# A change to a kernel

A Trainium2 kernel in raw Bass. Each change is traced through the code before it is run; then its result is given, and at the end why.

## The inputs

From the reference program:

~~~python
D_MODEL = 1024
BATCH = 1
SEQ = 1024
DEPTH = 2
EXPAND = 2
MIX_WIDTH = EXPAND * D_MODEL
HG_WIDTH = MIX_WIDTH // 2
HG_HEAD_DIM = 128
HG_HEADS = HG_WIDTH // HG_HEAD_DIM
HG_CHUNK = 64
ATT_WIDTH = MIX_WIDTH - HG_WIDTH
ATT_HEAD_DIM = 64
ATT_HEADS = ATT_WIDTH // ATT_HEAD_DIM
ATT_KV_HEADS = max(1, ATT_HEADS // 8)
ATT_GROUP = ATT_HEADS // ATT_KV_HEADS
KV_WIDTH = ATT_KV_HEADS * ATT_HEAD_DIM
WINDOW = 128
ATT_BLOCK = 128
ATT_SCALE = 1.0 / math.sqrt(ATT_HEAD_DIM)
ROPE_THETA = 10000.0
NORM_EPS = 1e-6
NEG_INF = -1e30
LB_FLOOR = 1e-20
SPLIT_SIZES = (HG_WIDTH, HG_WIDTH, HG_WIDTH, HG_WIDTH, ATT_WIDTH, KV_WIDTH, KV_WIDTH, ATT_WIDTH)
IN_WIDTH = int(sum(SPLIT_SIZES))
SPLIT_POINTS = tuple(int(v) for v in np.cumsum(SPLIT_SIZES)[:-1])
MIX_WIDTH_2 = D_MODEL
FOURIER_WIDTH = MIX_WIDTH_2 // 2
ATTN_WIDTH = MIX_WIDTH_2 - FOURIER_WIDTH
N_FOURIER_GROUPS = 4
FOURIER_GROUP_DIM = FOURIER_WIDTH // N_FOURIER_GROUPS
N_ATTN_HEADS = 4
ROT_DIM = HEAD_DIM // 4
def setup_inputs(seed=0):
    out = dict(first_inputs(seed))
    for name, value in second_inputs(seed + 1).items():
        if name != "x":
            out[name + "_2"] = value
    return out
def setup_inputs(seed=0):
    import zlib
    import numpy as np
    out = dict(_drawn_inputs(seed))
    spreads = {}
    factors = {'lb_param': 7.05,
     'sinks': 5.858,
     'norm_gain_2': 4.693,
     'q_norm_gain_2': 8.0,
     'k_norm_gain_2': 8.0,
     'lambda_q1_2': 8.0,
     'lambda_q2_2': 2.694,
     'lambda_k2_2': 6.113,
     'subln_gain_2': 8.0}
    for name, (base, spread) in spreads.items():
        noise = np.random.default_rng([zlib.crc32(name.encode()), seed]).standard_normal(out[name].shape)
        drawn = base * np.exp(spread * noise) if base else spread * noise
        out[name] = jnp.asarray(drawn.astype(out[name].dtype))
    for name, factor in factors.items():
        out[name] = (out[name] * factor).astype(out[name].dtype)
    return out
~~~

## The kernel

This version passes the check below. Parts that the changes do not touch are left out, as marked.

~~~python
import math
from contextlib import ExitStack
import numpy as np
import concourse.bass as bass
import concourse.mybir as mybir
F32 = mybir.dt.float32
F32R = mybir.dt.float32r
I32 = mybir.dt.int32
ACT = mybir.ActivationFunctionType
ALU = mybir.AluOpType
AX_X = mybir.AxisListType.X
P = 128
D = 1024
DT = D // P
S = 1024
ST = S // P
META = 16
T2 = S + META
DEPTH = 2
# ... lines 20 to 28 left out
WIDE = [64, 32]
# ... lines 30 to 41 left out
def constants():
# ... lines 43 to 62 left out
    half = 32
    inv = 10000.0 ** (-np.arange(half, dtype=np.float32) / half)
    ang = np.arange(S, dtype=np.float32)[None, :] * inv.astype(np.float32)[:, None]
    rope = np.zeros((P, 2, S), np.float32)
# ... lines 67 to 70 left out
class Count:
    def __init__(self, sem):
        self.sem, self.base, self.n = sem, 0, 0
    def enter(self, i, name):
        per_turn = TURNS[name]
        outer = (self.base, self.n, per_turn, name)
        self.base, self.n = self.base + self.n + i * per_turn, 0
        return outer
    def leave(self, outer, turns):
        base, n, per_turn, name = outer
        assert self.n == per_turn, ("TURNS", name, self.n)
        self.base, self.n = base, n + turns * per_turn
# ... lines 83 to 92 left out
xt_in0 xt_in1 xt_in2 xt_in3 xt_in4 xt_in5 xt_in6 xt_in7 std_ready xstd_ready xn_ready tr_ready hi_ready lo_ready hw_free res_out
xm_in mstd_ready xm_ready metat_ready meta_ready
w_in0 w_in1 w_in2 w_in3 w_split proj_ready proj_free
lnf_ready bb_ready dd_ready ee_ready kx_ready sd_ready at_ready ki_ready u_ready st_ready
o_ready sq_ready sum_ready rs_ready
# ... lines 98 to 104 stand in the diff
I_HEAD = 8 * HEADS
I_PAIR0 = I_HEAD + 6 + 2
I_A = I_PAIR0 + 4 * PAIRS - 2
# ... lines 108 to 130 left out
NK2 = [(i * P, min(P, T2 - i * P)) for i in range(9)]
NF = T2 // 2 + 1
# ... lines 133 to 136 left out
W_O2 = (3 * P, 3 * P, 2 * P + META)
# ... lines 138 to 159 left out
def block_of(n):
    return (META + (n - 1) * P, P) if n else (0, META)
# ... lines 162 to 168 left out
def step_items2(t):
    h, i = divmod(t, NB2)
# ... lines 171 to 177 left out
def lump2_of(t):
    h, i = divmod(t - 4, NB2)
# ... lines 180 to 189 left out
def constants2():
# ... lines 191 to 195 left out
    ang = np.arange(T2, dtype=np.float32)[None, :] * inv.astype(np.float32)[:, None]
# ... lines 197 to 206 left out
def build(nc, x, w_in, w_out, g_pre, g_post, lb_param, g_head, sinks, meta, norm_gain2, w_in2, w_fourier, q_gain2, k_gain2,
          lambda_q1, lambda_k1, lambda_q2, lambda_k2, subln_gain, w_out2, consts, lvl_mask, rope_tab, lam_tab, rope2_tab, dft, out):
    ctx = ExitStack()
    with ctx:
# ... lines 211 to 224 left out
        gpre = sb("gpre", [P, DT])
# ... lines 226 to 233 left out
        H = sb("H", [P, 2, DT * T2], F32R)
# ... lines 235 to 250 left out
        with ExitStack() as sA:
# ... lines 252 to 266 left out
            with ExitStack() as s2:
                catA = sb("catA", [P, PAIRS, S], F32, s2)
                KRAW, VRAW, QRAW = catA[:, 2, :], catA[:, 4, :], catA[:, 6, :]
                with ExitStack() as s3:
                    ropet = sb("ropet", [P, 2, S], F32, s3)
                    RQ = sb("RQ", [P, S], F32, s3)
                    KD = sb("KD", [P, 2, S], F32, s3)
                    VT = sb("VT", [P, ST, P], F32, s3)
                    QR = sb("QR", [P, 2, S], F32, s3)
# ... lines 276 to 278 left out
                    EZ = sb("EZ", [P, S], F32, s3)
# ... lines 280 to 287 left out
                XMA = Y0[0:META, 0:2, :].rearrange("p a b -> p (a b)")
                JMA = Y0[0:META, 2:4, :].rearrange("p a b -> p (a b)")
                MTA = Y0[:, 3, 0:DT * META]
        with ExitStack() as sB:
            with ExitStack() as s7:
                ST1 = sb("ST1", [JP, JT * NFP], F32, s7)
            KM = sb("KM", [P, 2, 2, T2], F32R, sB)
# ... lines 295 to 299 left out
            with ExitStack() as s8:
                QN = sb("QN", [P, 2, T2], F32, s8)
                VT2 = sb("VT2", [P, T2], F32, s8)
                sqo = sb("sqo", [P, 3 * P], F32, s8)
                rso = sb("rso", [P, 3 * P], F32, s8)
            with ExitStack() as s9:
                raw2 = sb("raw2", [P, 2, T2], F32, s9)
            under = sb("under", [P, DT * ST * P - 4 * T2], F32, sB)
            GB = sb("GB", [P, 2, T2], F32, sB)
            sb("to_line2", [P, 96], F32, sB)
            with ExitStack() as s7:
                UT = sb("UT", [P, 2, T2], F32, s7)
# ... lines 312 to 319 left out
            with ExitStack() as s8:
                QH = sb("QH", [P, 2, T2], F32R, s8)
                sb("to_line3", [P, 96], F32, s8)
                QL = sb("QL", [P, 2, T2], F32R, s8)
                VK = sb("VK", [P, 9, P], F32, s8)
                SR = sb("SR", [P, 2, T2], F32, s8)
                SQ, RT = SR[:, 0, :], SR[:, 1, :]
                CB = SR[:, :, :].rearrange("p c t -> p (c t)")[:, 0:2 * (CT2 - 1) * P].rearrange("p (s k t) -> p s k t", s=2, k=CT2 - 1)
                rope2 = sb("rope2", [P, 2, T2], F32, s8)
                SP = sb("SP", [P, 2, 2, T2], F32, s8)
                A2T = sb("A2T", [P, 9, 3 * P], F32, s8)
                st2 = sb("st2", [P, 2, 16], F32, s8)
            with ExitStack() as s9:
# ... lines 333 to 336 left out
                XMB = sb("XMB", [META, D], F32, s9)
                JMB = sb("JMB", [META, D], F32, s9)
                MTB = sb("MTB", [P, DT * META], F32, s9)
# ... lines 340 to 347 left out
        def bank(i, n=512):
            return psum[i][:, 0:n]
        def cc(col, n=P):
            return cst[:, col:col + n]
        def fence(eng, phase, but):
            for name in ("ph_act", "ph_dve", "ph_pool", "ph_pe"):
                if name != but:
                    eng.wait_ge(g(name), phase.value)
        def end_phase(eng, phase, name):
            phase.n += 1
# ... lines 358 to 360 left out
            eng.sem_inc(g("steps"), 1)
        def wide_blocks(tile, hs):
            first = 0 if hs == WIDE[0] else P // 2
# ... lines 364 to 369 stand in the diff
            return psum[4] if h == HEADS2 - 1 and ch == 2 else psum[ITEM2[("o", h, ch)] % 2]
        def x_tile(n, m):
            return (XT if X_SLOT[n] == 2 else XB[:, X_SLOT[n], :])[0:m, :]
# ... lines 373 to 383 left out
        def _(sp):
# ... lines 385 to 395 left out
            with sp.Fori(0, DEPTH) as L:
                with sp.Fori(0, HEADS) as h:
# ... lines 398 to 407 left out
                def rotate_queries(p, half):
# ... lines 409 to 414 left out
                    t = slice(512 * half, 512 * half + 512)
# ... lines 416 to 437 left out
                for dh in range(2):
                    with sp.Fori(0, CT // 2) as t:
# ... lines 440 to 449 left out
            with sp.Fori(0, DEPTH) as L:
                with sp.Fori(0, GROUPS) as gr:
# ... lines 452 to 540 left out
        def _(pool):
            own = Count(g("pool_chain"))
            link = chain(pool, own)
            phase = Count(None)
# ... lines 545 to 577 left out
            pool.dma_start(xres[META:T2, :], x[0]).then_inc(g("xres_in"), 16)
            pool.dma_start(xres[0:META, :], meta).then_inc(g("xres_in"), 16)
            with pool.Fori(0, DEPTH) as L:
                o_own = own.enter(L, "pool_A")
                o_ph = phase.enter(L, "phases_A")
# ... lines 583 to 685 left out
                for s in range(2):
                    pool.dma_start(XT2[:, s, :], xres[META + s * P:META + s * P + P, :]).then_inc(g(f"x_in{s % 2}"), 16)
# ... lines 688 to 697 left out
                for s in range(ST):
                    pool.wait_ge(g("xo_ready"), L * ST + s + 1)
                    apart(pool)
                    pool.dma_start(xres[META + s * P:META + s * P + P, :], XT2[:, s % 2, :]).then_inc(g("x_out"), 16)
# ... lines 702 to 705 left out
                    if s + 2 < ST:
                        pool.wait_ge(g("xn_ready"), (L + 1) * ST + s + 1)
                        apart(pool)
                        pool.dma_start(XT2[:, s % 2, :], xres[META + (s + 2) * P:META + (s + 2) * P + P, :]).then_inc(g(f"x_in{s % 2}"), 16)
                        if s == 1:
                            pool.dma_start(XMA, xres[0:META, :]).then_inc(g("xm_in"), 16)
# ... lines 712 to 714 left out
            with pool.Fori(0, DEPTH) as L:
                o_own = own.enter(L, "pool_B")
                o_ph = phase.enter(L, "phases_B")
# ... lines 718 to 757 left out
                def rows(n):
                    return xres[META + (n - 1) * P:META + n * P, :] if n else xres[0:META, :]
                def come(n):
                    pool.dma_start(x_tile(n, block_of(n)[1]), rows(n)).then_inc(g(f"bx_in{X_SLOT[n]}"), 16)
                def store(n):
                    if n:
                        pool.dma_start(out[0, n * P - P:n * P, :], x_tile(n, P)).then_inc(g("bx_out"), 16)
                    pool.dma_start(rows(n), x_tile(n, block_of(n)[1])).then_inc(g("bx_out"), 16)
# ... lines 766 to 781 left out
                WH2 = H[:, 0, 0:CT2 * D].rearrange("p (t e) -> p t e", t=CT2)
                WL2 = H[:, 1, 0:CT2 * D].rearrange("p (t e) -> p t e", t=CT2)
# ... lines 784 to 812 left out
                own.leave(o_own, DEPTH)
                phase.leave(o_ph, DEPTH)
        @block.tensor
        def _(pe):
            phase = Count(None)
            ident = cc(C_ID)
            pe.wait_ge(g("id_in"), 16)
            def turn(l, u, bk):
                half, d = divmod(u, DT)
                for s in range(4):
                    last = nc.tensor.transpose(psum[bk][:, s * P:s * P + P], XN[:, d, half * 4 + s, :], ident)
# ... lines 824 to 826 left out
            def turn_meta(l, bk, xm):
                pe.wait_ge(g("xm_ready"), l + 1)
                apart(pe)
                for d in range(DT):
                    last = nc.tensor.transpose(psum[bk][:, d * META:d * META + META], xm[:, d * P:d * P + P], ident[0:META, 0:META])
# ... lines 832 to 837 left out
            with pe.Fori(0, DEPTH) as L:
                o_ph = phase.enter(L, "phases_A")
                i0 = L * I_A
                def project(e, slot, item, half, k0=0, k1=DT, bk=None, new=False, beside=False):
# ... lines 842 to 844 left out
                    for k in range(k0, k1):
                        if beside and k < 4:
                            fresh(L, DT + k)
# ... lines 848 to 854 stand in the diff
                    if k1 == DT:
                        last.then_inc(g("proj_ready"), 1)
                e0 = 4 * HEADS
                def last_project(c):
                    k = LAST_KS * c
                    while k < LAST_KS * c + LAST_KS:
                        m, k0 = divmod(k, DT)
# ... lines 862 to 871 left out
                def head(h, par, nxt, first=False):
                    hh = L * HEADS + h
                    for c in range(NSLOT):
                        j, c2 = c // 2, c % 2
                        cs = slice(c * P, c * P + P)
# ... lines 877 to 879 left out
                        t2 = slice(c2 * P, c2 * P + P)
# ... lines 881 to 891 left out
                        if c == 0 and not first:
# ... lines 893 to 912 left out
                def head_sum(hh, half):
                    pe.wait_ge(g("sq_ready"), hh * 2 + half + 1)
                    nc.tensor.matmul(bank(7), cc(C_ONES), sqh[:, :], start=True, stop=True).then_inc(g("sum_ready"), 1)
                project(0, 0, 0, 0, bk=0, new=True)
                project(1, 1, 1, 0, 0, 4, bk=1)
# ... lines 918 to 920 left out
                project(1, 1, 1, 0, 4, DT, bk=1)
                project(0, 0, 2, 1, bk=0, new=True, beside=True)
                project(1, 1, 3, 1, bk=1)
# ... lines 924 to 926 left out
                head(0, 0, True, first=True)
                with pe.Fori(0, HEADS // 2 - 1) as j:
# ... lines 929 to 942 left out
                def scores(t):
                    p, n = divmod(t, 8)
# ... lines 945 to 991 left out
                end_phase(pe, phase, "ph_pe")
                fence(pe, phase, "ph_pe")
                e0 += 2 + 2 * PAIRS
                for t in range(CT):
                    pe.wait_ge(g("w_split"), L * W_A + e0 + t + 3)
                    pe.wait_ge(g("cl_ready"), L * 2 * CT + t + 1)
                    for s in range(ST):
                        for n, (c, part) in enumerate(((CHI, 0), (CHI, 1), (CLO, 0))):
                            last = nc.tensor.matmul(bank(s), c[:, t % 2, s, :], H[:, part, t * 512:t * 512 + 512],
# ... lines 1001 to 1005 left out
                for s in range(ST):
# ... lines 1007 to 1013 left out
                    for t in range(CT):
                        th = t // 8
# ... lines 1016 to 1018 left out
                        if t % 8 == 0:
                            pe.wait_ge(g("cl_ready"), L * 2 * CT + CT + 2 * s + th + 1)
                        if s == 0:
                            pe.wait_ge(g("w_split"), L * W_A + e0 + CT + t + 3)
                        for n, (c, part) in enumerate(((CHI, 0), (CHI, 1), (CLO, 0))):
                            last = nc.tensor.matmul(bank(s), c[:, th, t % 8, :], H[:, part, t * 512:t * 512 + 512],
# ... lines 1025 to 1030 left out
                phase.leave(o_ph, DEPTH)
            with pe.Fori(0, DEPTH) as L:
                o_ph = phase.enter(L, "phases_B")
                i0 = L * I_B + DEPTH * I_A
                def project2(e, slot, item, ch, k0=0, k1=DT, cols=CH2, new=None, beside=False):
# ... lines 1036 to 1039 left out
                    for k in range(k0, k1):
# ... lines 1041 to 1045 left out
                        for m, (w, part) in enumerate(((whi, 0), (whi, 1), (wlo, 0))):
                            last = nc.tensor.matmul(psum[item % 2][:, 0:n], w[:, slot, k, :], H[:, part, k * T2 + a:k * T2 + a + n],
# ... lines 1048 to 1062 left out
                def along_tokens(gr):
# ... lines 1064 to 1066 left out
                    for m in range(2):
                        for f, (a, n) in enumerate(FCH):
                            for j in range(JT):
                                for k, (u, t) in enumerate(((UH, TH), (UH, TL), (UL, TH))):
# ... lines 1071 to 1077 stand in the diff
                for u in range(DT, DT + 4):
                    turn(L + DEPTH, u, 4 + u % 4)
                project2(1, 1, 1, 0, 4, DT, cols=CHF)
# ... lines 1081 to 1100 left out
                end_phase(pe, phase, "ph_pe")
                def third(e, slot, ch, bk):
                    pe.wait_ge(g("w_split"), L * W_B + DEPTH * W_A + e + 3)
                    a, n = CH2[ch]
                    for k in range(DT):
                        for m, (w, part) in enumerate(((whi, 0), (whi, 1), (wlo, 0))):
                            last = nc.tensor.matmul(bk[:, 0:n], w[:, slot, k, :], H[:, part, k * T2 + a:k * T2 + a + n],
# ... lines 1108 to 1113 left out
                def product(n, dh, bk, tiles=range(CT2)):
# ... lines 1115 to 1118 left out
                    for t in tiles:
# ... lines 1120 to 1122 left out
                        for i, (c, part) in enumerate(((hi, 0), (hi, 1), (lo, 0))):
                            last = nc.tensor.matmul(bk[0:m, :], c[:, n % 2, t, 0:m], H[:, part, b:b + 512],
                                                    start=t == 0 and i == 0, stop=t == CT2 - 1 and i == 2)
                    return last
                def item(kind, h, ch):
                    n = ITEM2[(kind, h, ch)]
                    bk = psum[n % 2]
                    pe.wait_ge(g("proj_free"), i0 + n + 1)
                    if kind in "kqvg":
                        e = 2 * GROUPS + TILES2.index((kind, h))
                        last = third(e, e % 2, ch, bk)
                    elif kind == "vt":
                        pe.wait_ge(g("proj_free"), i0 + ITEM2[("v", h, 2)] + 1 + 2)
                        for at, k in enumerate(((0, 1, 2, 3), (4, 5, 6, 7), (8,))[ch]):
                            a, m = NK2[k]
                            last = nc.tensor.transpose(bk[0:m, at * P:at * P + P], VT2[:, a:a + m], ident)
                    elif kind == "y":
                        last = product(ch // 2, ch % 2, bk)
                    elif kind == "o":
                        pe.wait_ge(g("sqo_ready"), (L * HEADS2 + h) * 3 + ch + 1)
                        w = W_O2[ch]
                        bk = sum_bank(h, ch)
                        if h == HEADS2 - 1 and ch == 2:
                            pe.wait_ge(g("s_free"), (L * NS2 + NS2) * 6 + 3)
                        last = nc.tensor.matmul(bk[:, 0:w], cc(C_ONES), sqo[:, 0:w], start=True, stop=True)
                    else:
                        a, w = CH2[ch]
                        pe.wait_ge(g("sq2_ready"), L * 2 * HEADS2 + 2 * h + 1 + (kind == "sq"))
                        last = nc.tensor.matmul(bk[:, 0:w], cc(C_BLK), SQ[:, a:a + w], start=True, stop=True)
                    last.then_inc(g("proj_ready"), 1)
                def scores2(t, k):
                    h, i = divmod(t, NB2)
                    j, c = divmod(k, 2)
# ... lines 1156 to 1160 left out
                    bk = psum[2 + k % 3][0:nq, 0:n]
                    nc.tensor.matmul(bk, QH[:, c, q0:q0 + nq], KM[:, h % 2, c, a:a + n], start=True, stop=False)
                    nc.tensor.matmul(bk, QL[:, c, q0:q0 + nq], KM[:, h % 2, c, a:a + n], start=False, stop=True).then_inc(g("s_ready"), 1)
# ... lines 1164 to 1184 left out
                for t in range(NS2 + 2):
                    h, i = divmod(t, NB2)
                    first, second = step_items2(t)
                    lump = lump2_of(t)
                    if i == 0 and 0 < h < HEADS2:
                        item(*first[0])
                        first = first[1:]
# ... lines 1192 to 1205 left out
                    for it in first:
# ... lines 1207 to 1247 left out
                phase.leave(o_ph, DEPTH)
        @block.scalar
        def _(act):
            own = Count(g("act_chain"))
            link = chain(act, own)
            phase = Count(None)
# ... lines 1254 to 1260 left out
                act.wait_ge(g(f"xt_in{s}"), 16)
                link(nc.scalar.activation(sqjunk[:, :], XS[:, s, :], ACT.Square, accum_out=rstat[:, s:s + 1]))
# ... lines 1263 to 1273 stand in the diff
                nc.scalar.activation(r, r, ACT.Sqrt, scale=1.0 / D, bias=eps[:, :]).then_inc(g("xstd_ready"), 1)
            def square_meta(xm, junk):
                r = rstat[0:META, ST:ST + 1]
                link(nc.scalar.activation(junk, xm, ACT.Square, accum_out=r))
                nc.scalar.activation(r, r, ACT.Sqrt, scale=1.0 / D, bias=eps[0:META, :]).then_inc(g("mstd_ready"), 1)
            for s in range(half):
                square_in(s)
            act.wait_ge(g("eps_ready"), 1)
            root_in(0)
            square_in(half)
# ... lines 1284 to 1298 stand in the diff
                def evac(item, bk, *steps):
                    act.wait_ge(g("proj_ready"), i0 + item + 1)
                    for out, func, scale in steps:
                        last = nc.scalar.activation(out, bank(bk), func, scale=scale)
                    last.then_inc(g("proj_free"), 1)
                def head_item(h, par, c, item=None):
                    j, th = divmod(c, 2)
                    t = slice(512 * th, 512 * th + 512)
                    z = catH[:, bass.ds(h, 1), t].rearrange("p o t -> p (o t)")
                    steps = (((KB[:, par, t], ACT.Sigmoid, -1.0), (BB[:, par, t], ACT.Sigmoid, 1.0)),
                             ((QB[:, par, t], ACT.Silu, 1.0),), ((IT[:, par, t], ACT.Copy, 1.0),), ((z, ACT.Silu, 1.0),))[j]
                    evac(h * 8 + c if item is None else item, th if item is None else item % 2, *steps)
                def head_log(h, par, late=0):
                    act.wait_ge(g("proj_free"), i0 + h * 8 + 2 + 2 + late)
                    nc.scalar.activation(BB[:, par, :], BB[:, par, :], ACT.Ln, scale=lnscale[:, bass.ds(h, 1)],
                                         bias=lnbias[:, bass.ds(h, 1)]).then_inc(g("lnf_ready"), 1)
                def decays(qq, par, j):
                    act.wait_ge(g("dd_ready"), qq + 1)
                    own.n += 1
                    nc.scalar.activation(EX[:, j, EX_QNEAR, :], EX[:, j, EX_KNEAR, :], ACT.Exp, scale=-1.0).then_inc(own.sem, 1)
                    for c in range(2 * j, 2 * j + 2):
                        t = slice((c % 2) * P, (c % 2) * P + P)
                        nc.scalar.activation(EX[:, j, EX_END, t], BB[:, par, c * P:c * P + P], ACT.Exp, scale=-1.0, bias=BB[:, par, c * P + P - 1:c * P + P])
# ... lines 1322 to 1324 left out
                def norm_square(hh, half):
                    act.wait_ge(g("o_ready"), hh * 2 + half + 3)
                    nc.scalar.activation(sqh[:, :], bank(4 + half), ACT.Square).then_inc(g("sq_ready"), 1)
                def norm_rstd(hh, half):
                    act.wait_ge(g("sum_ready"), hh * 2 + half + 1)
                    link(nc.scalar.activation(rsh[:, :], bank(7), ACT.Ln, scale=1.0 / P, bias=eps[:, :]))
                    nc.scalar.activation(rsh[:, :], rsh[:, :], ACT.Exp, scale=-0.5).then_inc(g("rs_ready"), 1)
                halves = [slice(0, 512), slice(512, 1024)]
                def last_item(m):
                    evac(I_HEAD + m, m % 2, ((KRAW, VRAW, QRAW)[m // 2][:, halves[m % 2]], ACT.Copy, 1.0 if m < 4 else 0.125))
                def head(h, par, nxt, first=False):
                    hh = L * HEADS + h
                    for c in range(NSLOT):
                        act.wait_ge(g("sd_ready"), hh * 8 + c + 1)
                        nc.scalar.copy(KI[:, c % 2, :, :].rearrange("p a b -> p (a b)"), psum[3][:, P:3 * P]).then_inc(g("ki_ready"), 1)
                        if c == 0 and not first:
# ... lines 1341 to 1361 left out
                                    last_item(m)
                    norm_square(hh, 1)
                    if not nxt:
# ... lines 1365 to 1371 stand in the diff
                apart(act)
                nc.scalar.preload_act_table_set(LOG_EXP)
                head_log(0, 0, 1)
# ... lines 1375 to 1382 left out
                head(0, 0, True, first=True)
                with act.Fori(0, HEADS // 2 - 1) as j:
                    o_h = own.enter(j, "act_h")
                    head(j * 2 + 1, 1, True)
                    head(j * 2 + 2, 0, True)
                    own.leave(o_h, HEADS // 2 - 1)
                head(HEADS - 1, 1, False)
                for n in range(2):
                    evac(I_HEAD + 6 + n, n, (VT[:, 4 * n:4 * n + 4, :].rearrange("p a b -> p (a b)"), ACT.Copy, 1.0))
                def pair_item(item):
# ... lines 1393 to 1395 left out
                    if kind == "q":
                        evac(it, it % 2, (QR[:, p % 2, t], ACT.Copy, 0.125))
                    else:
                        if p:
                            act.wait_ge(g("zs_ready"), (L * PAIRS + p) * 2 + half - 1)
                        evac(it, it % 2, (EZ[:, t], ACT.Tanh, 0.5), (catA[:, p, t], ACT.Copy, 0.5))
                apart(act)
                nc.scalar.preload_act_table_set(EXP_TANH)
                for t in range(PAIRS * 8 + 2):
                    p, n = divmod(t, 8)
# ... lines 1406 to 1421 left out
                    if t < PAIRS * 8:
                        w = slice(P, 2 * P) if n == 0 else slice(0, 2 * P)
# ... lines 1424 to 1429 left out
                end_phase(act, phase, "ph_act")
                fence(act, phase, "ph_act")
# ... lines 1432 to 1443 left out
                for s in range(ST):
                    act.wait_ge(g("y_ready"), L * 2 * ST + s + 1)
                    nc.scalar.copy(Y0[:, s, :], bank(s)).then_inc(g("y0_ready"), 1)
# ... lines 1447 to 1450 left out
                    act.wait_ge(g("xo_ready"), L * ST + s + 1)
                    square_out(L, s, XT2[:, s % 2, :])
                for s in range(ST):
# ... lines 1454 to 1460 stand in the diff
                        act.wait_ge(g("xm_in"), L * 16 + 16)
                        square_meta(XMA, JMA)
                    link(nc.scalar.activation(sqy[:, :], Y0[:, s, :], ACT.Square, accum_out=ssy[:, s:s + 1]))
                    if s < ST - 1:
                        high(CT + 2 * s + 2)
                        high(CT + 2 * s + 3)
# ... lines 1467 to 1481 stand in the diff
                i0 = L * I_B + DEPTH * I_A
                apart(act)
                act.dma_start(ST0[:, :], dft[:, 0, :]).then_inc(g("tab_in0"), 16)
# ... lines 1485 to 1487 left out
                def evac2(item, odd, out, n, func=ACT.Copy, scale=1.0, bias=0.0, p=P, at=0, bk=None):
                    act.wait_ge(g("proj_ready"), i0 + item + 1)
                    nc.scalar.activation(out, (psum[odd] if bk is None else bk)[0:p, at:at + n], func, scale=scale, bias=bias).then_inc(g("proj_free"), 1)
                def thirds(item, first, dst, func=ACT.Copy, chunks=range(3), **kw):
                    for ch in chunks:
                        a, n = CH2[ch]
                        evac2(item + ch, (first + ch) % 2, dst[:, a:a + n], n, func, **kw)
# ... lines 1495 to 1509 left out
                for u in range(DT, 2 * DT):
                    high_in(L + DEPTH, u, 4 + u % 4)
# ... lines 1512 to 1519 left out
                for m in range(2):
                    last = nc.scalar.copy(AW[:, m, :, :].rearrange("p g e -> p (g e)"), bank(2 + m))
# ... lines 1522 to 1543 left out
                end_phase(act, phase, "ph_act")
                fence(act, phase, "ph_act")
# ... lines 1546 to 1551 left out
                def take(kind, h, ch):
# ... lines 1553 to 1564 left out
                    if kind == "vt":
# ... lines 1566 to 1569 left out
                        else:
                            evac2(n, n % 2, VK[0:META, 8, :], P, p=META)
                    elif kind == "o":
# ... lines 1573 to 1575 left out
                        nc.scalar.activation(rso[:, 0:w], rso[:, 0:w], ACT.Exp, scale=-0.5).then_inc(g("rso_ready"), 1)
# ... lines 1577 to 1586 left out
                    if ch == 2 and kind in ("sk", "sq"):
# ... lines 1588 to 1590 left out
                        nc.scalar.activation(RT[:, :], RT[:, :], ACT.Exp, scale=-0.5).then_inc(g("rx_ready"), 1)
# ... lines 1592 to 1642 left out
                for t in range(NS2 + 2):
                    h, i = divmod(t, NB2)
                    first, second = step_items2(t)
                    lump = lump2_of(t)
                    nxt = h < HEADS2 - 1
                    for it in first:
# ... lines 1649 to 1658 left out
                    if t < NS2:
# ... lines 1660 to 1662 left out
                        for c in range(2):
                            last = nc.scalar.activation(SP[0:nq, t % 2, c, :], SP[0:nq, t % 2, c, :], ACT.Exp, scale=-1.0, bias=st[:, 8 + c:9 + c], accum_out=st[:, 10 + c:11 + c])
# ... lines 1665 to 1683 left out
                    if ("g", h, 2) in first + second and not nxt:
# ... lines 1685 to 1692 left out
                def new_rows2(n):
# ... lines 1694 to 1696 left out
                    else:
                        square_meta(x_tile(0, META), JMB[:, :])
# ... lines 1699 to 1706 left out
                for u in range(DT - 1):
                    act.wait_ge(g("hw_free"), (L + DEPTH) * (DT - 1) + u + 1)
                    high_in(L + DEPTH + 1, u, 4 + u % 4)
                act.wait_ge(g("by_ready"), (L + 1) * (ST + 1 - EARLY2))
                high_in(L + DEPTH + 1, DT - 1, 7)
# ... lines 1712 to 1714 left out
                own.leave(o_own, DEPTH)
                phase.leave(o_ph, DEPTH)
        @block.vector
        def _(dve):
# ... lines 1719 to 1726 left out
            phase = Count(None)
            V = nc.vector
# ... lines 1729 to 1739 stand in the diff
            def scale_in(s):
                V.tensor_scalar(XN[:, :, s, :], XS[:, s, :].rearrange("p (d t) -> p d t", d=DT), rstat[:, s:s + 1], None, ALU.mult).then_inc(g("xn_ready"), 1)
# ... lines 1742 to 1745 left out
            def scale_meta(l, dst, xm):
                dve.wait_ge(g("mstd_ready"), l + 1)
                link(V.reciprocal(rstat[0:META, ST:ST + 1], rstat[0:META, ST:ST + 1]))
                V.tensor_scalar(dst, xm, rstat[0:META, ST:ST + 1], None, ALU.mult).then_inc(g("xm_ready"), 1)
            def gain_meta(l, bk, mt):
                dve.wait_ge(g("metat_ready"), l + 1)
                gb = gpre[:, :].rearrange("p (d o) -> p d o", o=1).to_broadcast([P, DT, META])
                link(V.tensor_tensor(mt.rearrange("p (d t) -> p d t", d=DT), bank(bk, DT * META).rearrange("p (d t) -> p d t", d=DT), gb, ALU.mult))
            def place_meta(mt):
                m3 = mt.rearrange("p (d t) -> p d t", d=DT)
                mhi = H[:, 0, :].rearrange("p (d t) -> p d t", d=DT)[:, :, 0:META]
                mlo = H[:, 1, :].rearrange("p (d t) -> p d t", d=DT)[:, :, 0:META]
                link(V.tensor_copy(mhi, m3))
                V.tensor_tensor(mlo, m3, mhi.bitcast(F32), ALU.subtract).then_inc(g("meta_ready"), 1)
            for s in range(ST):
# ... lines 1761 to 1764 left out
                if s == half - 1:
                    dve.wait_ge(g("par_in"), 16)
# ... lines 1767 to 1773 stand in the diff
            V.tensor_tensor(lbp[:, 0, :], lbp[:, 0, :], lbe[:, 0, :], ALU.subtract).then_inc(g("lb_diff"), 1)
            dve.wait_ge(g("lb_exp"), 1)
            link(V.tensor_tensor(lb_all[:, 0, :], lbe[:, 0, :], lbe[:, 1, :], ALU.add))
# ... lines 1777 to 1788 stand in the diff
                V.tensor_copy(sink[:, :], sink_all[:, Ld, :].rearrange("p l t -> p (l t)"))
                lb = lb_all[:, Ld, :].rearrange("p l t -> p (l t)")
                link(V.tensor_scalar(oml[:, :], lb, -1.0, 1.0, ALU.mult, ALU.add))
# ... lines 1792 to 1802 left out
                def weighted(qq, par, j, late):
                    x = (KB, QB)[late][:, par, j * 256:j * 256 + 256]
                    steps = []
                    for hs in WIDE:
                        w = slice(hs, 2 * hs) if late else slice(0, hs)
                        steps.append((wide_blocks(EX[:, j, EX_LATE if late else EX_EARLY, :], hs), wide_tokens(x, hs, w)))
                    for li, hs in enumerate(LEVELS):
                        w = slice(hs, 2 * hs) if late else slice(0, hs)
# ... lines 1811 to 1820 left out
                def scores(hh, c, beside):
                    dve.wait_ge(g("sd_ready"), hh * 8 + c + 1)
                    apart(dve)
                    for rows, cols, s, t in ((slice(0, 64), slice(0, 64), slice(0, 64), slice(64, 128)),
                                             (slice(64, 96), slice(64, 96), slice(0, 32), slice(32, 64)),
                                             (slice(96, 128), slice(96, 128), slice(64, 96), slice(96, 128))):
                        own.n += 1
                        V.tensor_copy(AT[s, c % 2, t], psum[2][rows, cols]).then_inc(own.sem, 1)
# ... lines 1829 to 1849 left out
                def normed(hh, h, half):
                    dve.wait_ge(g("rs_ready"), hh * 2 + half + 1)
                    link(V.scalar_tensor_tensor(sqh[:, :], bank(4 + half), ghead[:, :], rsh[:, :], ALU.mult, ALU.mult))
                    z = catH[:, bass.ds(h, 1), 512 * half:512 * half + 512].rearrange("p o t -> p (o t)")
                    link(V.tensor_tensor(z, z, sqh[:, :], ALU.mult))
                def head(h, par, nxt, first=False):
                    hh = L * HEADS + h
                    for c in range(NSLOT):
# ... lines 1858 to 1869 left out
                        if c == 0 and not first:
# ... lines 1871 to 1884 left out
                head(0, 0, True, first=True)
                with dve.Fori(0, HEADS // 2 - 1) as j2:
                    o_h = own.enter(j2, "dve_h")
                    head(j2 * 2 + 1, 1, True)
                    head(j2 * 2 + 2, 0, True)
                    own.leave(o_h, HEADS // 2 - 1)
                head(HEADS - 1, 1, False)
                def gated(p, half):
# ... lines 1893 to 1895 left out
                    V.tensor_tensor(z, bank(7), z, ALU.mult).then_inc(g("cata_ready"), 1)
                def silu(p, half):
                    t = slice(512 * half, 512 * half + 512)
                    dve.wait_ge(g("proj_free"), i0 + PAIR_ITEM[("z", p, half)] + 1 + 2)
                    V.scalar_tensor_tensor(catA[:, p, t], EZ[:, t], 1.0, catA[:, p, t], ALU.add, ALU.mult).then_inc(g("zs_ready"), 1)
                for t in range(PAIRS * 8 + 1):
                    p, n = divmod(t, 8)
# ... lines 1903 to 1912 left out
                    w = slice(P, 2 * P) if n == 0 else slice(0, 2 * P)
                    nw = P if n == 0 else 2 * P
                    wp = slice(P, 2 * P) if n == 1 else slice(0, 2 * P)
# ... lines 1916 to 1944 left out
                end_phase(dve, phase, "ph_dve")
                fence(dve, phase, "ph_dve")
# ... lines 1947 to 1951 left out
                def finish(s):
# ... lines 1953 to 1956 left out
                    link(V.scalar_tensor_tensor(bank(s), bank(s), r, gpost[:, 512:D], ALU.mult, ALU.mult))
                    dve.wait_ge(g(f"x_in{s % 2}"), (L * (ST // 2) + s // 2 + 1) * 16)
                    V.tensor_tensor(XT2[:, s % 2, 0:512], XT2[:, s % 2, 0:512], Y0[:, s, :], ALU.add)
                    V.tensor_tensor(XT2[:, s % 2, 512:D], bank(s), XT2[:, s % 2, 512:D], ALU.add).then_inc(g("xo_ready"), 1)
                for u in range(CT + 2):
                    low(u)
                for s in range(ST):
                    if s == 5:
                        scale_meta(L, XMA, XMA)
# ... lines 1966 to 1973 stand in the diff
                        low(CT + 2 * s + 2)
# ... lines 1975 to 1988 stand in the diff
                i0 = L * I_B + DEPTH * I_A
                for u in range(DT, 2 * DT):
                    low_in(L + DEPTH, u, 4 + u % 4)
# ... lines 1992 to 2007 left out
                def fold(gr):
                    dve.wait_ge(g("proj_free"), i0 + 6 * gr + (3 if gr else 4) + 2)
                    u = UT[:, gr % 2, :]
                    V.tensor_tensor(UF[:, 0, 1:NF - 1], u[:, 1:NF - 1], u[:, T2 - 1:NF - 1:-1], ALU.add)
                    V.tensor_tensor(UF[:, 1, 1:NF - 1], u[:, 1:NF - 1], u[:, T2 - 1:NF - 1:-1], ALU.subtract)
                    V.tensor_copy(UF[:, 0, 0:NF:NF - 1], u[:, 0:NF:NF - 1]).then_inc(g("fold_ready"), 1)
                for gr in range(GROUPS):
# ... lines 2015 to 2029 left out
                    V.tensor_tensor(GB[:, gr % 2, NF:T2], GB[:, gr % 2, NF:T2], QS[:, NF - 2:0:-1], ALU.mult).then_inc(g("fcat_ready"), 1)
                end_phase(dve, phase, "ph_dve")
                fence(dve, phase, "ph_dve")
# ... lines 2033 to 2054 left out
                def low_keys(h):
                    dve.wait_ge(g("khi_ready"), L * HEADS2 + h + 1)
                    for c in range(2):
                        r = slice(HD2 * c, HD2 * c + HD2)
                        last = V.tensor_tensor(QN[r, 1, :].bitcast(F32R), QN[r, 1, :], KM[r, h % 2, c, :].bitcast(F32), ALU.subtract)
                    last.then_inc(g("klo_ready"), 1)
                def low_queries(h, part):
                    dve.wait_ge(g("qhi_ready"), L * 2 * HEADS2 + 2 * h + part + 1)
                    t = slice(S, T2) if part else slice(0, S)
                    for c in range(2):
                        r = slice(HD2 * c, HD2 * c + HD2)
                        last = V.tensor_tensor(QL[r, c, t], QN[r, 0, t], QH[r, c, t].bitcast(F32), ALU.subtract)
                    last.then_inc(g("qlo_ready"), 1)
                def evacuate(t, k):
                    nq = NK2[t % NB2][1]
                    j, c = divmod(k, 2)
# ... lines 2071 to 2157 left out
                for n in range(EARLY2, ST + 1):
# ... lines 2159 to 2173 left out
                    bk = ((n + 1) % 2) * 2
                    V.tensor_tensor(xb[:, 0:512], psum[bk][0:m, :], xb[:, 0:512], ALU.add)
                    V.tensor_tensor(xb[:, 512:D], psum[bk + 1][0:m, :], xb[:, 512:D], ALU.add).then_inc(g("bxo_ready"), 1)
# ... lines 2177 to 2197 left out
~~~

## The check

Each version is built for the chip and then run in the instruction-level simulator with its race detector on. The run must end, and the outputs must be finite and agree with the reference within bounds. A version can fail by a data race, a semaphore race, a deadlock, NaN or inf, wrong values, a read of memory that it has not written, or a refusal by the build. The simulator fills memory that was never written with NaN and refuses most reads of bytes that still belong to an earlier tile.

## Change 1, to the kernel above

~~~diff
--- before.py
+++ after.py
@@ -98,7 +98,7 @@
 rope_in rot_in0 rot_in1 kd_in ropek_ready qr_ready zs_ready sc_ready sm_ready nm_ready ex_ready p_ready prt_ready pt_ready oa_ready cata_ready
 ch_ready cl_ready y_ready y0_ready stdy_ready xo_ready x_in0 x_in1 x_out gp_in
 ph_act ph_dve ph_pool ph_pe act_chain dve_chain pool_chain""".split()
-TURNS = {"act_A": 81, "act_h": 12, "dve_A": 741, "dve_h": 112, "pool_A": 163, "pool_h": 24, "pool_w": 2, "phases_A": 1,
+TURNS = {"act_h": 12, "dve_h": 112, "pool_A": 163, "pool_h": 24, "pool_w": 2, "phases_A": 1,
          "act_B": 17, "dve_B": 121, "pool_B": 38, "phases_B": 1}
 W_A = 4 * HEADS + 2 + 2 * PAIRS + 2 * CT
 WP_A = W_A // 2
@@ -364,6 +364,10 @@
             return tile.rearrange("p (c x) -> p c x", c=2)[:, :, first:first + P // 2].rearrange("p c (b s) -> p c b s", s=hs)
         def wide_tokens(tile, hs, part):
             return tile.rearrange("p (c b w) -> p c b w", c=2, w=2 * hs)[:, :, :, part]
+        def half_rows(l, u):
+            th, d = divmod(u, DT)
+            a = d * S + 512 * th if l < DEPTH else d * T2 + META + 512 * th
+            return slice(a, a + 512)
         def gate_rows(h):
             return GB[:, 1, :] if h < HEADS2 - 1 else VT2[:, :]
         def sum_bank(h, ch):
@@ -848,7 +852,7 @@
                             turn(L, DT + 4 + k, 4 + k)
                         elif new:
                             fresh(L, half * DT + k)
-                        a = k * T2 + META + 512 * half
+                        a = k * S + 512 * half
                         for n, (w, part) in enumerate(((whi, 0), (whi, 1), (wlo, 0))):
                             last = nc.tensor.matmul(bank(half if bk is None else bk), w[:, slot, k, :], H[:, part, a:a + 512],
                                                     start=k == 0 and n == 0, stop=k == DT - 1 and n == 2)
@@ -1071,7 +1075,7 @@
                                     last = nc.tensor.matmul(psum[4 + 2 * m + f][:, 0:n], u[:, j, m, :], t[:, m, j * NFP + a:j * NFP + a + n],
                                                             start=j == 0 and k == 0, stop=j == JT - 1 and k == 2)
                     last.then_inc(g("pq_ready"), 1)
-                pe.wait_ge(g("meta_ready"), L + DEPTH)
+                pe.wait_ge(g("meta_ready"), L + 1)
                 project2(0, 0, 0, 0, cols=CHF, new=0)
                 project2(1, 1, 1, 0, 0, 4, cols=CHF)
                 pe.wait_ge(g("xn_ready"), (L + DEPTH) * ST + ST)
@@ -1263,11 +1267,10 @@
             def root_in(s):
                 r = rstat[:, s:s + half]
                 nc.scalar.activation(r, r, ACT.Sqrt, scale=1.0 / D, bias=eps[:, :]).then_inc(g("std_ready"), 1)
-            def high_in(l, u, bk):
-                th, d = divmod(u, DT)
+            def high_in(l, u, bk, first=DEPTH):
+                d = u % DT
                 act.wait_ge(g("tr_ready"), l * 2 * DT + u + 1)
-                a = d * T2 + META + 512 * th
-                nc.scalar.activation(H[:, 0, a:a + 512], bank(bk), ACT.Copy, scale=gpre[:, d:d + 1]).then_inc(g("hi_ready"), 1)
+                nc.scalar.activation(H[:, 0, half_rows(first, u)], bank(bk), ACT.Copy, scale=gpre[:, d:d + 1]).then_inc(g("hi_ready"), 1)
             def square_out(l, s, xo):
                 link(nc.scalar.activation(XN[:, :, s, :], xo.rearrange("p (d t) -> p d t", d=DT), ACT.Square, accum_out=rstat[:, s:s + 1]))
                 r = rstat[:, s:s + 1]
@@ -1284,15 +1287,13 @@
             square_in(half + 1)
             act.wait_ge(g("gain_ready"), 1)
             for u in range(DT):
-                high_in(0, u, 2 + u % 4)
+                high_in(0, u, 2 + u % 4, 0)
             square_in(half + 2)
             square_in(half + 3)
             root_in(half)
             act.wait_ge(g("lb_diff"), 1)
             nc.scalar.activation(lbe[:, :, :], lbp[:, :, :], ACT.Exp).then_inc(g("lb_exp"), 1)
-            with act.Fori(0, DEPTH) as L:
-                o_own = own.enter(L, "act_A")
-                o_ph = phase.enter(L, "phases_A")
+            for L in range(DEPTH):
                 i0 = L * I_A
                 apart(act)
                 act.dma_start(lvl[:, :], lvl_mask).then_inc(g("lvl_in"), 16)
@@ -1365,7 +1366,7 @@
                         norm_rstd(hh, 1)
                 head_item(0, 0, 0, 0)
                 for u in range(DT, 2 * DT):
-                    high_in(L, u, 4 + u % 4)
+                    high_in(L, u, 4 + u % 4, L)
                 for item, c in ((1, 2), (2, 1)):
                     head_item(0, 0, c, item)
                 act.wait_ge(g("par_ready"), L + 1)
@@ -1454,7 +1455,7 @@
                     if s == ST - 1:
                         for u in range(2):
                             act.wait_ge(g("hw_free"), L * (DT - 1) + u + 1)
-                            high_in(L + 1, u, 2 + u % 4)
+                            high_in(L + 1, u, 2 + u % 4, L + 1)
                     if s:
                         new_rows(s - 1)
                     if s == 4:
@@ -1467,15 +1468,13 @@
                     else:
                         for u in range(2, DT - 1):
                             act.wait_ge(g("hw_free"), L * (DT - 1) + u + 1)
-                            high_in(L + 1, u, 2 + u % 4)
+                            high_in(L + 1, u, 2 + u % 4, L + 1)
                     act.wait_ge(g("y_ready"), L * 2 * ST + ST + s + 1)
                     link(nc.scalar.activation(sqy[:, :], bank(s), ACT.Square, accum_out=ssy[:, ST + s:ST + s + 1]))
                     link(nc.scalar.activation(ssy[:, s:s + 1], ssy[:, ST + s:ST + s + 1], ACT.Identity, bias=ssy[:, s:s + 1]))
                     nc.scalar.activation(ssy[:, s:s + 1], ssy[:, s:s + 1], ACT.Sqrt, scale=1.0 / D, bias=eps[:, :]).then_inc(g("stdy_ready"), 1)
-                high_in(L + 1, DT - 1, 5)
+                high_in(L + 1, DT - 1, 5, L + 1)
                 new_rows(ST - 1)
-                own.leave(o_own, DEPTH)
-                phase.leave(o_ph, DEPTH)
             with act.Fori(0, DEPTH) as L:
                 o_own = own.enter(L, "act_B")
                 o_ph = phase.enter(L, "phases_B")
@@ -1729,11 +1728,11 @@
             half = ST // 2
             V.memset(gall[:, 2 * DEPTH, :], 1.0)
             V.memset(eps[:, :], EPS).then_inc(g("eps_ready"), 1)
-            def low_in(l, u, bk):
-                th, d = divmod(u, DT)
+            def low_in(l, u, bk, first=DEPTH):
+                d = u % DT
                 dve.wait_ge(g("hi_ready"), l * 2 * DT + u + 1)
-                a = d * T2 + META + 512 * th
-                V.scalar_tensor_tensor(H[:, 1, a:a + 512], bank(bk), gpre[:, d:d + 1], H[:, 0, a:a + 512].bitcast(F32),
+                rows = half_rows(first, u)
+                V.scalar_tensor_tensor(H[:, 1, rows], bank(bk), gpre[:, d:d + 1], H[:, 0, rows].bitcast(F32),
                                        ALU.mult, ALU.subtract).then_inc(g("lo_ready"), 1)
             def next_gain(l):
                 V.tensor_copy(gpre[:, :], gall[:, bass.ds(l, 1), :].rearrange("p l t -> p (l t)"))
@@ -1767,7 +1766,7 @@
                     V.tensor_copy(gpre[:, :], gall[:, 0, :]).then_inc(g("gain_ready"), 1)
                     dve.wait_ge(g("gain_ready"), 1)
                     for u in range(DT):
-                        low_in(0, u, 2 + u % 4)
+                        low_in(0, u, 2 + u % 4, 0)
             dve.wait_ge(g("lb_in"), 16)
             link(V.tensor_tensor(lbe[:, 0, :], lbp[:, 0, :], lbp[:, 1, :], ALU.max))
             V.tensor_tensor(lbp[:, 1, :], lbp[:, 1, :], lbe[:, 0, :], ALU.subtract)
@@ -1777,12 +1776,10 @@
             link(V.reciprocal(lb_all[:, 1, :], lb_all[:, 0, :]))
             link(V.tensor_tensor(lb_all[:, 1, :], lbe[:, 1, :], lb_all[:, 1, :], ALU.mult))
             link(V.memset(lb_all[:, 0, :], 0.0))
-            with dve.Fori(0, DEPTH) as L:
-                o_own = own.enter(L, "dve_A")
-                o_ph = phase.enter(L, "phases_A")
+            for L in range(DEPTH):
                 i0 = L * I_A
                 for u in range(DT, 2 * DT):
-                    low_in(L, u, 4 + u % 4)
+                    low_in(L, u, 4 + u % 4, L)
                 dve.wait_ge(g("par2_in"), 48)
                 Ld = bass.ds(L, 1)
                 V.tensor_copy(ghead[:, :], ghead_all[:, Ld])
@@ -1966,8 +1963,8 @@
                     if s == 6:
                         gain_meta(L, 2, MTA)
                     if s == ST - 1:
-                        low_in(L + 1, 0, 2)
-                        low_in(L + 1, 1, 3)
+                        low_in(L + 1, 0, 2, L + 1)
+                        low_in(L + 1, 1, 3, L + 1)
                     if s:
                         scale_out(L, s - 1, XT2[:, (s - 1) % 2, :])
                     if s < ST - 1:
@@ -1975,14 +1972,13 @@
                         low(CT + 2 * s + 3)
                     else:
                         for u in range(2, DT - 1):
-                            low_in(L + 1, u, 2 + u % 4)
+                            low_in(L + 1, u, 2 + u % 4, L + 1)
                         dve.wait_ge(g("y_ready"), L * 2 * ST + 2 * ST)
-                        place_meta(MTA)
+                        if L == DEPTH - 1:
+                            place_meta(MTA)
                     finish(s)
-                low_in(L + 1, DT - 1, 5)
+                low_in(L + 1, DT - 1, 5, L + 1)
                 scale_out(L, ST - 1, XT2[:, (ST - 1) % 2, :])
-                own.leave(o_own, DEPTH)
-                phase.leave(o_ph, DEPTH)
             with dve.Fori(0, DEPTH) as L:
                 o_own = own.enter(L, "dve_B")
                 o_ph = phase.enter(L, "phases_B")
~~~

### Trace

1. Hunks in order.
 - `TURNS` loses `act_A` and `dve_A`; `phases_A` stays.
 - New `half_rows(l, u)`: columns `d * S + 512 * th` for l < 2, otherwise `d * T2 + META + 512 * th`.
 - PE `project` reads `H` at `k * S + 512 * half`.
 - PE in B waits `meta_ready >= L + 1` instead of `L + DEPTH`.
 - `high_in` and `low_in` take `first` and use `half_rows` for `H[:, 0]` and `H[:, 1]`.
 - The scalar and vector A loops become Python `range(DEPTH)`, with their `enter`/`leave` pairs gone.
 - Call sites pass `0`, `L` or `L + 1`; calls in B keep the default.
 - `place_meta(MTA)` runs only at L = 1.

2. Layout, writers against readers. Layer 0, first half: `high_in(0, u, 2 + u % 4, 0)` for u = 0..7 writes columns 1024u to 1024u+512. Layer 0, second half: `high_in(L, u, 4 + u % 4, L)`, u = 8..15, writes 1024d+512 to 1024d+1024. PE reads `k * S + 512 * half`: k = 3, half 0 reads 3072..3584, which u = 3 wrote; k = 7, half 1 reads 7680..8192, which u = 15 wrote. The low parts use the same `half_rows`. Layer 1: the first half comes from `high_in(L + 1, ..., L + 1)` at L = 0, so first = 1 < 2 and it is the S layout; the second half has first = L = 1, also S. The PE loop remains a `Fori` with one address formula, and both layers match it.

3. Layer 2, the first of B. At L = 1 the call passes first = 2, so u = 0 writes 16..528 and u = 7 writes 7296..7808. B's `high_in(L + DEPTH, u, 4 + u % 4)` defaults to 2: u = 8 writes 528..1040. `project2` reads `k * T2 + a`. All of B's calls use the default, so no register value enters the Python comparison `l < DEPTH`. The largest column is 7280 + 16 + 1024 = 8320 = DT * T2, inside `H`. The width is 512 fp32 in every case, equal to `bank(bk)`.

4. Does an early `high_in` now overwrite output weights that PE still needs? `H[:, part, t * 512:t * 512 + 512]` holds weight tile t, 16 tiles over 0..8192. The old row u covered 1040u+16 to 1040u+528: u = 0 touched tiles 0 and 1, u = 3 (3136..3648) tiles 6 and 7, u = 6 (6256..6768) tiles 12 and 13. The new row u lies exactly in tile 2u: 0, 6, 12. The wait `hw_free >= L * (DT - 1) + u + 1` is kept, and PE takes tiles in rising t in each s. Its increment line is left out, but the new row needs only a tile which the old row also covered, and L = 1 still uses the old rows. PE consumes tiles in order, and matmuls complete in program order by the Trainium skill's TensorE page, so the release suffices for the smaller footprint if it does for the older one.

5. Row u = 7 at L = 0 takes tile 14. Its `high_in(L + 1, DT - 1, 5, L + 1)` stands after the s = 7 wait `y_ready >= L * 2 * ST + ST + s + 1`, that is 16, when every s has its second product. Rows 8..15 cover the odd tiles and come in the next turn, after that wait on the scalar engine; the vector engine waits `hi_ready` for each u. The odd tiles are therefore free too.

6. In the other direction, do new output weights land on tokens still being projected? The weight writes come after `fence(act, phase, "ph_act")` and `fence(dve, phase, "ph_dve")`, which wait for PE's phase; PE's `end_phase` follows the pair projections. New token rows end at 8192, entirely in the region the weights already covered. That `proj_ready` wait closes the question.

7. Meta columns. The old `place_meta` at L = 0 would write d * 1040 to +16, e.g. 1040..1056 inside row u = 1 of the S layout. It is skipped there. At L = 1 it runs after `y_ready >= 32`, when no weight is needed, and its columns lie in the gaps of the T2 rows. The hi/lo dependency inside it is `link`ed as before. The value of `MTA` from L = 0 has no printed reader; it is rewritten by `gain_meta` at L = 1, from an `XMA` reloaded under `xm_in`, with Y0 copies of L = 1 behind the phase fences.

8. `meta_ready` counts. A gives one increment, at L = 1. PE at B L = 0 waits 1: reached exactly by that `place_meta`. At B L = 1 it waits 2, reached by B's own placement for the next layer (that call is left out). Old values were 2 and 3 with two increments in A, so both sides drop by one. No other printed wait names `meta_ready`; left-out lines cannot be checked.

9. What did the skipped `place_meta` order? `y_ready` is waited before the `if`, so that wait remains. `gain_meta` ends in its own `link`, so its read of bank 2 is finished by the engine's chain before `low_in(L + 1, 0, 2, ...)`. Nothing else hangs on the removed two instructions.

10. Counters. `phase` on scalar and vector: n goes 1 at L = 0 and 2 at L = 1. On PE, `enter` gives base L and n = 1, thus 1 and 2; `leave` gives 2. B enters from 2 on all. `own`: with the loop unrolled, `own.n` runs on, one link fewer in vector L = 0; the 741 assertion is gone with its `leave`. Nested `own.enter(j, "act_h")` adds base + n, and `leave` restores base with n + turns * 12, valid at either layer. B's `own.enter(L, "dve_B")` starts from whatever total is reached.

11. Names with a plain integer L. `bass.ds(L, 1)` with an int is already exercised: `head(0, ...)` uses `bass.ds(h, 1)` with h = 0. The L part of the wait values becomes a constant. Closures defined in the loop are called in the same trip, so they see the right L. `half_rows` takes Python u everywhere printed. Operands keep dtype, partitions and engines; the offsets are multiples of 512 elements, aligned for fp32.

12. Forecast. No fault was found in the printed lines. The riskiest access is the L = 0 write of layer 1's rows over weights still in use; it is closed by tile 2u being within the old footprint under the unchanged `hw_free` wait. The meta clobber is closed by `if L == DEPTH - 1:`, and the count by `L + 1`. What remains open is a left-out reader of `H`, or a left-out wait on `meta_ready`. The version is expected to pass.

Verdict before the run: it passes the check (chance of passing: 88 in 100).

### Result

The version passed the check.

## Why change 1 passed

A near version deadlocked:

~~~text
DeadlockException: Deadlock detected!
simulate(): machine quiescent with 40 timeline(s) still parked — deadlock:
  core 0 I-12835: parked on SemWait { wait: SyncWait { sync_type: semaphore, id: 173, ant_name: Some("cl_ready"), wait_mode: sem_ge_reg, wait_value: None, wait_reg: Some("PE_tmp_12832") }, receive_overhead_ns: 29 }
  c
~~~

From that version to this one:

~~~diff
--- before.py
+++ after.py
@@ -1295,5 +1295,4 @@
             nc.scalar.activation(lbe[:, :, :], lbp[:, :, :], ACT.Exp).then_inc(g("lb_exp"), 1)
             for L in range(DEPTH):
-                o_ph = phase.enter(L, "phases_A")
                 i0 = L * I_A
                 apart(act)
@@ -1477,5 +1476,4 @@
                 high_in(L + 1, DT - 1, 5, L + 1)
                 new_rows(ST - 1)
-                phase.leave(o_ph, DEPTH)
             with act.Fori(0, DEPTH) as L:
                 o_own = own.enter(L, "act_B")
@@ -1780,5 +1778,4 @@
             link(V.memset(lb_all[:, 0, :], 0.0))
             for L in range(DEPTH):
-                o_ph = phase.enter(L, "phases_A")
                 i0 = L * I_A
                 for u in range(DT, 2 * DT):
@@ -1983,5 +1980,4 @@
                 low_in(L + 1, DT - 1, 5, L + 1)
                 scale_out(L, ST - 1, XT2[:, (ST - 1) % 2, :])
-                phase.leave(o_ph, DEPTH)
             with dve.Fori(0, DEPTH) as L:
                 o_own = own.enter(L, "dve_B")
~~~

The near version went wrong in the phase counters: they are all that the diff above changes. `enter` sets the base to `self.base + self.n + i * per_turn`, and `leave` adds `turns * per_turn` to the outer `n`. That arithmetic describes a body written once and repeated by `Fori`.

In this version scalar and vector make neither call on `phase` in A, so `end_phase`'s `phase.n += 1` counts 1 at L = 0 and 2 at L = 1. PE, still under `Fori`, counts base L plus 1, also 1 and 2. The fences agree, and B starts from 2 on these engines.

The near version kept both calls inside `for L in range(DEPTH)`. The L = 0 `leave` set n to 2; the L = 1 `enter` made the base 0 + 2 + 1 = 3; after `end_phase` the count is 4 (taking `value` as base plus n, whose definition is left out). PE's counter can reach only 2 in A, so `fence(act, phase, "ph_act")` and `fence(dve, phase, "ph_dve")` at L = 1 wait for 4 for ever. The vector engine's `low(u)` work after its fence never starts.

The message shows a PE wait on `cl_ready`. Likely this is the second layer's wait for that work; the message names no layer. The rule comes from the code: repeat arithmetic must not be applied again on each unrolled trip.

The trace in hindsight. The forecast was right. Step 10 decided it: "n goes 1 at L = 0 and 2 at L = 1" on scalar and vector, matching PE. It did not say that keeping the pairs would give 4, but its counts are correct.

Step 11 is false in "the offsets are multiples of 512 elements": with first = 2, `half_rows` gives 16 for u = 0 and 7296 for u = 7, multiples of 16. These fp32 offsets are still element-aligned.

Step 4 rested on PE's left-out `hw_free` increment, step 8 on B's left-out placement, step 9 on the left-out `link`. The pass settles, for the simulator, the doubts left open in step 12: a left-out reader of `H`, or another wait on `meta_ready`.

To carry over. When a hardware loop becomes a Python loop, recompute each build-time counter per trip: `enter`/`leave` pairs that scale by trip number and trip count must go, so that fence values match engines still looping.
